# A change to a kernel

A Trainium2 kernel in Tile. Each change is traced through the code before it is run; then its result is given, and at the end why.

## The inputs

From the reference program:

~~~python
D_MODEL = 1024
BATCH = 1
SEQ = 256
DEPTH = 2
N_META = 16
D_CONV = 512
CONV_A_WIDTH = 3
DN_HEADS = 4
DN_HEAD_DIM = 128
DN_DIM = DN_HEADS * DN_HEAD_DIM
DN_CONV_WIDTH = 4
DN_CHUNK = 64
D_MIX = D_CONV + DN_DIM
IN_DIM = 3 * D_CONV + 4 * DN_DIM + 2 * DN_HEADS
SWA_HEADS = 16
SWA_KV_HEADS = 4
SWA_HEAD_DIM = 64
SWA_WINDOW = 128
SWA_BLOCK = 128
D_FF = 2816
FFN_CONV_WIDTH = 3
EPS = 1e-6
N_EVEN = (DEPTH + 1) // 2
N_ODD = DEPTH // 2
N_HEADS = 16
HEAD_DIM = D_MODEL // N_HEADS
D_FF_2 = 4 * D_MODEL
N_MIXERS = 2
N_A_LAYERS = (DEPTH + 1) // 2
N_B_LAYERS = DEPTH // 2
NUM_BUCKETS = 32
MAX_DISTANCE = 128
MOBA_BLOCK = 256
MOBA_TOPK = 3
MOBA_Q_CHUNK = 64
DSA_Q_LORA = 256
DSA_KV_LORA = 256
IDX_HEADS = 8
IDX_DIM = 64
DSA_TOPK_MAX = 256
DSA_Q_CHUNK = 128
DSA_IN_DIM = DSA_Q_LORA + DSA_KV_LORA + IDX_DIM + IDX_HEADS
NEG = -1e30
_drawn_inputs = setup_inputs
def setup_inputs(seed=0):
    out = dict(first_inputs(seed))
    for name, value in second_inputs(seed + 1).items():
        if name != "x":
            out[name + "_2"] = value
    return out
def setup_inputs(seed=0):
    import zlib
    import numpy as np
    out = dict(_drawn_inputs(seed))
    spreads = {}
    factors = {'swa_q_norm_w': 5.555,
     'swa_k_norm_w': 5.458,
     'swa_sinks': 8.0,
     'dsa_g_q_2': 3.002,
     'dsa_g_kv_2': 4.969}
    for name, (base, spread) in spreads.items():
        noise = np.random.default_rng([zlib.crc32(name.encode()), seed]).standard_normal(out[name].shape)
        drawn = base * np.exp(spread * noise) if base else spread * noise
        out[name] = __import__('jax').numpy.asarray(drawn.astype(out[name].dtype))
    for name, factor in factors.items():
        out[name] = (out[name] * factor).astype(out[name].dtype)
    return out
~~~

## The kernel

This version passes the check below. Parts that the changes do not touch are left out, as marked.

~~~python
import math
from contextlib import ExitStack
import concourse.bass as bass
import concourse.tile as tile
from concourse import mybir
from concourse._compat import with_exitstack
F32 = mybir.dt.float32
F32R = mybir.dt.float32r
BF16 = mybir.dt.bfloat16
I32 = mybir.dt.int32
AF = mybir.ActivationFunctionType
OP = mybir.AluOpType
AX = mybir.AxisListType
P = 128
D = 1024
NB = D // P
SEQ = 256
META = 16
T1 = META + SEQ
FF1 = 2816
NF1 = FF1 // P
FF2 = 4096
NF2 = FF2 // P
# ... lines 24 to 29 stand in the diff
    at = 0
    for name, n in sizes:
        table[name] = (at, n)
        at += n
    return at
N_SMALL = _columns(SMALL, [
    ("g", 72), ("wba", 64), ("wix", 64), ("a_log", 4), ("dt_bias", 4), ("conv_a", 12), ("dn_conv", 48),
    ("ffn_conv", 132), ("dn_norm", 1), ("qn", 1), ("kn", 1), ("gq", 2), ("gkv", 2), ("sinks", 16),
    ("smeta", 8), ("rel", 16),
])
N_CONST = _columns(CONST, [
# ... lines 41 to 47 stand in the diff
@with_exitstack
def kernel_body(
    ctx: ExitStack,
    tc: tile.TileContext,
    xT: bass.AP,
    small: bass.AP,
    const: bass.AP,
    w_mix: bass.AP,
    w_mix_out: bass.AP,
    swa_wq: bass.AP,
    swa_wk: bass.AP,
    swa_wv: bass.AP,
# ... lines 60 to 74 left out
):
    nc = tc.nc
    act = nc.scalar.activation
    keep = ctx.enter_context(tc.tile_pool(name="keep", bufs=1))
    wraw = ctx.enter_context(tc.tile_pool(name="wraw", bufs=3))
    wsplit = ctx.enter_context(tc.tile_pool(name="wsplit", bufs=3))
    work = ctx.enter_context(tc.tile_pool(name="work", bufs=3))
    tiny = ctx.enter_context(tc.tile_pool(name="tiny", bufs=4))
# ... lines 83 to 85 left out
    ps_st = ctx.enter_context(tc.tile_pool(name="ps_st", bufs=1, space=bass.MemoryType.PSUM))
# ... lines 87 to 91 left out
    xgh = keep.tile([P, NB, T1], F32R, name="xgh")
    xgl = keep.tile([P, NB, T1], F32R, name="xgl")
    ones = keep.tile([P, P], F32, name="ones")
    nc.gpsimd.memset(ones, 1.0)
    def S(name, *shape):
        a, n = SMALL[name]
        ap = sm[:, a:a + n]
        if len(shape) == 2:
            return ap.rearrange("p (a b) -> p a b", b=shape[1])
        if len(shape) == 3:
            return ap.rearrange("p (a b c) -> p a b c", b=shape[1], c=shape[2])
        return ap
    def load_const(pool, first, last):
        a, e = CONST[first][0], sum(CONST[last])
        t = pool.tile([P, e - a], F32, name=f"const_{first}")
        nc.scalar.dma_start(t, const[:, a:e])
        return lambda name: t[:, CONST[name][0] - a:sum(CONST[name]) - a]
    C = load_const(keep, "ident", "blk2")
    ident, blk2 = C("ident"), C("blk2")
    def mm_tile(name="mm"):
        return ps_mm.tile([P, 512], F32, name=name, tag="mm")
    def at_tile(name="at"):
        return ps_at.tile([P, 512], F32, name=name, tag="at")
# ... lines 115 to 122 left out
    def split(h, l, src):
        act(h, src, AF.Copy)
        nc.vector.tensor_sub(l, src, h.bitcast(F32))
    def linear(src, n_out, rhs, consume, T, step=0):
        nk = src.shape[0] // P
        kb = min(nk, 8)
        step = step or 2048 // kb // P * P
        for c in range(0, n_out * P, step):
            w = min(step, n_out * P - c)
            if nk == kb:
                h, l = load_w(src[:, c:c + w], kb, w)
                for m in range(w // P):
                    ps = mm_tile()
                    mm3(ps[:, :T], h, l, m, rhs, 0, kb, nk)
                    consume(c // P + m, ps[:, :T])
                continue
            pss = [mm_tile() for _ in range(w // P)]
            for k0 in range(0, nk, kb):
                kn = min(kb, nk - k0)
                h, l = load_w(src[k0 * P:(k0 + kn) * P, c:c + w], kn, w)
                for m in range(w // P):
                    mm3(pss[m][:, :T], h, l, m, rhs, k0, kn, nk)
                    if k0 + kn == nk:
                        consume(c // P + m, pss[m][:, :T])
# ... lines 147 to 152 left out
    def linear_tok(src, lhs, blocks, consume):
        nk = src.shape[0] // P
        step = 256
        wide = 2048 // nk // step * step
        for c0 in range(0, src.shape[1], wide):
            w = min(wide, src.shape[1] - c0)
            h, l = load_w(src[:, c0:c0 + w], nk, w)
            for c in range(0, w, step):
                for b in blocks:
                    ps = mm_tile()
                    rows = None
                    for k in range(nk):
                        xh, xl = lhs(k, b)
                        rows = xh.shape[1]
                        wh, wl = h[:, k, c:c + step], l[:, k, c:c + step]
                        for i, (x_, w_) in enumerate(((xh, wh), (xl, wh), (xh, wl))):
                            nc.tensor.matmul(ps[:rows, :step], x_, w_, start=(k == 0 and i == 0),
                                             stop=(k == nk - 1 and i == 2))
                    consume(b, c0 + c, ps[:rows, :step])
    def starts(T):
        return [0, P] if T == SEQ else [0, T - SEQ, T - P]
    def bcast_rows(dst_ps, col, T):
        for b, s in enumerate(starts(T)):
            n = (T - SEQ) if (T != SEQ and b == 0) else P
            nc.tensor.transpose(dst_ps[:, s:s + n], col(b, n), ident[:n, :n])
    class Norm:
# ... lines 179 to 181 left out
        def block(self, n):
            T = self.T
            src = xs[:, n, self.off:]
# ... lines 185 to 187 left out
            else:
                sq = work.tile([P, T1], F32, name="n_sq", tag="n_sq", bufs=2)
                act(sq[:, :T], src, AF.Square)
                nc.gpsimd.tensor_add(self.acc[:, :T], self.acc[:, :T], sq[:, :T])
            act(xgh[:, n, :T], src, AF.Copy, scale=g)
            nc.vector.scalar_tensor_tensor(xgl[:, n, :T], src, g, xgh[:, n, :T].bitcast(F32),
                                           op0=OP.mult, op1=OP.subtract)
        def finish(self):
            T = self.T
            st_ = starts(T)
            st = ps_st.tile([P, 512], F32, name="n_st", tag="st")
            for b, s in enumerate(st_):
                nc.tensor.matmul(st[:, b:b + 1], self.acc[:, s:s + P], ones[:, 0:1], start=True, stop=True)
            self.col = rsqrt_cols(st[:, :len(st_)], len(st_), 1.0 / D)
            ps = at_tile("n_bc")
# ... lines 203 to 210 stand in the diff
        for _ in range(3):
            nc.vector.tensor_mul(t, y, y)
            nc.vector.scalar_tensor_tensor(t, t, -0.5, a, op0=OP.mult, op1=OP.mult)
            nc.vector.scalar_tensor_tensor(y, t, 1.5, y, op0=OP.add, op1=OP.mult)
        return y
    def rhs_x(off=0, T=None):
        def f(k):
            e = T1 if T is None else off + T
            return xgh[:, k, off:e], xgl[:, k, off:e]
        return f
    def conv(dst, src, taps, T):
        n = len(taps)
        nc.vector.tensor_scalar(dst, src[:, n - 1:n - 1 + T], taps[n - 1], None, op0=OP.mult)
        for i in range(n - 2, -1, -1):
            nc.vector.scalar_tensor_tensor(dst, src[:, i:i + T], taps[i], dst, op0=OP.mult, op1=OP.add)
    def residual(norm, off, rb=None, x_off=0):
        T = T1 - x_off
        def consume(n, ps):
            dst = xs[:, n, x_off:]
            if rb is None:
                nc.vector.tensor_add(dst, dst, ps)
            else:
                t = work.tile([P, T1], F32, name="res", tag="res", bufs=2)
                nc.vector.tensor_mul(t[:, :T], ps, rb)
                nc.vector.tensor_add(dst, dst, t[:, :T])
            norm.block(n)
        return consume
    def even_mixer(norm, nxt):
        with ExitStack() as cx:
            pool = cx.enter_context(tc.tile_pool(name="em", bufs=1))
            em2 = cx.enter_context(tc.tile_pool(name="em2", bufs=2))
            C = load_const(pool, "tri", "lvl")
# ... lines 243 to 345 left out
                def consume(m, ps):
                    m += m0
                    t = em2.tile([P, 3 + T1], F32, name="cpad", tag="cpad")
                    nc.gpsimd.memset(t[:, 0:3], 0.0)
                    nc.vector.tensor_mul(t[:, 3:], ps, norm.rb)
                    cv = em2.tile([P, T1], F32, name="cv", tag="cv")
                    conv(cv, t, [dn_conv[:, m, i:i + 1] for i in range(4)], T1)
                    act(qkv[:, m], cv, AF.Silu)
# ... lines 354 to 424 left out
                Pm = em2.tile([P, nh, P], F32, name="Pm", tag=f"Pm{c}", bufs=1)
# ... lines 426 to 480 left out
                a = at_tile("oT")
# ... lines 482 to 500 left out
            a = at_tile("s0")
# ... lines 502 to 504 left out
            a = at_tile("om")
# ... lines 506 to 573 left out
    def conv_ffn(layer, norm, off, x_off, nxt):
# ... lines 575 to 578 left out
        with ExitStack() as cx:
            pool = cx.enter_context(tc.tile_pool(name=f"ff{layer}", bufs=1))
            p2 = cx.enter_context(tc.tile_pool(name=f"ff{layer}b", bufs=3))
            hh = pool.tile([P, NF1, Tv], F32R, name="hh")
            hl = pool.tile([P, NF1, Tv], F32R, name="hl")
            for c in range(0, NF1, 2):
                sg = {}
                def gate(m, ps):
# ... lines 587 to 589 left out
                    nc.vector.tensor_mul(t[:, pad:pad + Tg], ps, norm.rb[:, :Tg])
                    cv = p2.tile([P, T1], F32, name="fc", tag="fc")
                    conv(cv[:, :Tv], t, [taps[:, layer, c + m, i:i + 1] for i in range(3)], Tv)
                    sg[m] = p2.tile([P, T1], F32, name="fs", tag="fs")
                    act(sg[m][:, :Tv], cv[:, :Tv], AF.Silu)
                def val(m, ps):
                    t = p2.tile([P, T1], F32, name="fv", tag="fv")
                    nc.vector.tensor_mul(t[:, :Tv], ps, sg[m][:, :Tv])
                    split(hh[:, c + m], hl[:, c + m], t[:, :Tv])
                up = ffn_up[layer]
                linear(up[:, c * P:c * P + 256], 2, rhs_x(0, Tg), gate, Tg)
                linear(up[:, FF1 + c * P:FF1 + c * P + 256], 2, rhs_x(vo, Tv), val, Tv)
# ... lines 602 to 695 stand in the diff
                act(se, se, AF.Exp)
# ... lines 697 to 775 stand in the diff
        C = load_const(pool, "hot", "e32")
        lhs = pool.tile([33, 16], F32, name="rel33")
        nc.vector.tensor_add(lhs, S("rel")[0:33], C("e32")[0:33])
        ps = ps_st.tile([P, 512], F32, name="bv", tag="st")
        nc.tensor.matmul(ps[0:16, 0:383], lhs, C("hot")[0:33, 0:383], start=True, stop=True)
        bv = pool.tile([16, 383], F32, name="bvs")
        act(bv, ps[0:16, 0:383], AF.Copy, scale=-1.0)
        skew = dram.tile([16, P, 384], F32, name="skew")
# ... lines 784 to 793 stand in the diff
            a = at_tile("sc")
            q_ = qT[half * 64:(half + 1) * 64, h // 2]
            k_ = kT[half * 64:(half + 1) * 64, h // 2]
# ... lines 797 to 837 stand in the diff
            p2 = cx.enter_context(tc.tile_pool(name="mo2", bufs=2))
            qT = pool.tile([P, NB, SEQ], F32, name="qT")
            kT = pool.tile([P, NB, SEQ], F32, name="kT")
            V = pool.tile([P, 2, D], F32, name="V")
            oh = pool.tile([P, NB, SEQ], F32R, name="oh")
            ol = pool.tile([P, NB, SEQ], F32R, name="ol")
            rb = norm.rb[:, :SEQ]
            for c in range(4):
                linear(moba_qkv[:, c * 256:c * 256 + 256], 2, rhs_x(0, SEQ),
                       lambda m, ps: nc.vector.scalar_tensor_tensor(qT[:, c * 2 + m], ps, -0.125, rb,
                                                                    op0=OP.mult, op1=OP.mult), SEQ)
                linear(moba_qkv[:, D + c * 256:D + c * 256 + 256], 2, rhs_x(0, SEQ),
                       lambda m, ps: nc.vector.tensor_mul(kT[:, c * 2 + m], ps, rb), SEQ)
                linear_tok(moba_qkv[:, 2 * D + c * 256:2 * D + c * 256 + 256],
# ... lines 852 to 858 stand in the diff
        with ExitStack() as cx:
            pool = cx.enter_context(tc.tile_pool(name="ds", bufs=1))
            p2 = cx.enter_context(tc.tile_pool(name="ds2", bufs=2))
            rb = norm.rb[:, :SEQ]
            C = load_const(pool, "causal", "causal")
            early = pool.tile([P, 8, SEQ], F32, name="early", tag="oh")
            cs, qi = early[:, 0:4], early[:, 4:8]
# ... lines 866 to 868 left out
            st = {}
            def c_block(m0, gname):
                def consume(m, ps):
                    i = m0 + m
                    nc.vector.tensor_mul(cs[:, i], ps, rb)
                    sq = work.tile([P, T1], F32, name="csq", tag="n_sq", bufs=2)
                    act(sq[:, :SEQ], cs[:, i], AF.Square)
                    if m == 0:
                        st[m0] = p2.tile([P, SEQ], F32, name="cacc", tag="xb", bufs=3)
                        nc.gpsimd.tensor_copy(st[m0], sq[:, :SEQ])
                        return
                    nc.gpsimd.tensor_add(st[m0], st[m0], sq[:, :SEQ])
                    t = ps_st.tile([P, 512], F32, name="cst", tag="st")
                    for b in range(2):
                        nc.tensor.matmul(t[:, b:b + 1], st[m0][:, b * P:(b + 1) * P], ones[:, 0:1],
                                         start=True, stop=True)
                    r = rsqrt_cols(t[:, 0:2], 2, 1.0 / 256)
                    a = at_tile("cbc")
                    bcast_rows(a, lambda b, n: r[:, b:b + 1].to_broadcast([P, P]), SEQ)
                    for j in range(2):
                        nc.vector.scalar_tensor_tensor(cs[:, m0 + j], cs[:, m0 + j], S(gname)[:, j:j + 1],
                                                       a[:, :SEQ], op0=OP.mult, op1=OP.mult)
                        split(ch[:, m0 + j], cl[:, m0 + j], cs[:, m0 + j])
# ... lines 892 to 899 left out
            for b in range(2):
                for k in range(NB):
                    s = META + b * P
                    nc.tensor.matmul(wpv[:, b], xs[:, k, s:s + P], wg[:, k], start=(k == 0), stop=(k == NB - 1))
            wi = pool.tile([P, 2, 8], F32, name="wi")
            nc.vector.tensor_mul(wi, wpv, norm.col[:, 0:2, None].to_broadcast([P, 2, 8]))
            nc.vector.tensor_scalar(wi, wi, 8.0 ** -0.5 * 64.0 ** -0.5, None, op0=OP.mult)
            rq = lambda k: (ch[:, k], cl[:, k])
            rkv = lambda k: (ch[:, 2 + k], cl[:, 2 + k])
            linear(dsa_qi, 4, rq, lambda m, ps: act(qi[:, m], ps, AF.Copy), SEQ)
            sc = pool.tile([P, 384], F32, name="scr")
            spans = ((0, P), (P, 3 * P))
            for h in range(8):
                half = h % 2
                a = at_tile("isc")
                q_ = qi[half * 64:(half + 1) * 64, h // 2]
# ... lines 916 to 922 stand in the diff
                    nc.vector.scalar_tensor_tensor(sc[:, s:e], r[:, s:e], wi[:, t, h:h + 1], prev[:, s:e],
                                                   op0=OP.mult, op1=OP.add)
            for i in range(8):
                for s, e in spans:
                    m8 = tiny.tile([P, 8], F32, name="m8", tag="m8")
                    nc.vector.max(m8, sc[:, s:e])
                    nc.vector.match_replace(sc[:, s:e], m8, sc[:, s:e], -3.0 * BIG)
            sel = pool.tile([P, 384], F32, name="sel")
            nc.vector.tensor_scalar(sel, sc, -2.0 * BIG, BIG, op0=OP.is_gt, op1=OP.mult)
            qT = pool.tile([P, NB, SEQ], F32, name="qT")
            kT = pool.tile([P, NB, SEQ], F32, name="kT")
            V = pool.tile([P, 2, D], F32, name="V")
            linear(dsa_uq, NB, rq, lambda m, ps: act(qT[:, m], ps, AF.Copy, scale=-0.125), SEQ)
            linear(dsa_uk, NB, rkv, lambda m, ps: act(kT[:, m], ps, AF.Copy), SEQ)
            linear_tok(dsa_uv, lambda k, b: (ch[:, 2 + k, b * P:(b + 1) * P], cl[:, 2 + k, b * P:(b + 1) * P]),
                       range(2), lambda b, c, ps: act(V[:, b, c:c + 256], ps, AF.Copy))
            def extra(h):
                t = p2.tile([P, 384], F32, name="xb", tag="xb", bufs=3)
                nc.gpsimd.tensor_add(t[:, 0:P], nbias[:, h, P:], sel[:, 0:P])
                nc.gpsimd.tensor_add(t[:, P:], nbias[:, h], sel[:, P:])
                return t[:, 0:P], t[:, P:]
# ... lines 944 to 950 stand in the diff
        with ExitStack() as cx:
            pool = cx.enter_context(tc.tile_pool(name=f"ml{layer}", bufs=1))
            p2 = cx.enter_context(tc.tile_pool(name=f"ml{layer}b", bufs=3))
            hh = pool.tile([P, NF2, SEQ], F32R, name="hh")
            hl = pool.tile([P, NF2, SEQ], F32R, name="hl")
            def up(m, ps):
                r = p2.tile([P, SEQ], F32, name="mr", tag="mr")
                nc.vector.scalar_tensor_tensor(r, ps, 0.0, norm.rb[:, :SEQ], op0=OP.max, op1=OP.mult)
                t = p2.tile([P, SEQ], F32, name="mt", tag="mt")
                act(t, r, AF.Square)
                split(hh[:, m], hl[:, m], t)
            linear(mlp_up[layer], NF2, rhs_x(0, SEQ), up, SEQ)
            linear(mlp_down[layer], NB, lambda k: (hh[:, k], hl[:, k]), residual(nxt, 0, None, META), SEQ)
            nxt.finish()
    class Final(Norm):
        def block(self, n):
            src = xs[:, n, META:]
            if n == 0:
                act(self.acc[:, :SEQ], src, AF.Square)
            else:
                sq = work.tile([P, T1], F32, name="n_sq", tag="n_sq", bufs=2)
# ... lines 972 to 981 left out
    with tc.tile_pool(name="start", bufs=1) as p0:
# ... lines 983 to 1009 left out
    late2 = ctx.enter_context(tc.tile_pool(name="late2", bufs=1))
    nbias = late2.tile([P, 16, 256], F32, name="nbias")
    with tc.tile_pool(name="bias", bufs=1) as bpool:
# ... lines 1013 to 1031 left out
def _constants():
# ... lines 1033 to 1035 left out
    def put(name, val):
        s, n = CONST[name]
        a[:val.shape[0], s:s + n] = val
    same = i[:, None] // 32 == i[None, :] // 32
# ... lines 1040 to 1044 left out
    put("rep", (i[:META, None] == i[None, :] % 32))
    put("hmask", i[:, None] // 32 == np.arange(4)[None, :])
    put("blk2", i[:, None] // 64 == np.arange(2)[None, :])
    pair = (i[:, None] % 2 == 1) & (i[None, :] == i[:, None] - 1)
    put("pair", -1.0 * pair[:, 0::2])
    put("pairT", -1.0 * pair.T[:, 1::2])
    lv = []
    for l in range(1, LEVELS):
        b = 1 << l
        cols = i[(i // b) % 2 == 0]
        lv.append(i[:, None] // b == cols[None, :] // b + 1)
    put("lvl", np.concatenate(lv, 1))
    own = np.where(le.T, 0.0, BIG)
# ... lines 1058 to 1063 stand in the diff
    n = np.maximum(d, 0)
    large = 16 + (np.log(np.maximum(n, 1).astype(np.float32) / 16) / math.log(8.0) * 16).astype(np.int32)
    bucket = np.where(n < 16, n, np.minimum(large, 31))
    hot = np.zeros((33, 384))
    hot[:32, :383] = (np.arange(32)[:, None] == bucket[None, :]) & (d >= 0)[None, :]
    hot[32, :383] = np.where(d < 0, -BIG, 0.0)
    put("hot", hot)
    e32 = np.zeros((33, 16))
    e32[32] = 1.0
    put("e32", e32)
    full = np.zeros((P, P))
    put("causal", np.concatenate([-own, full, -own], 1))
    return a
def _layout(inp):
# ... lines 1078 to 1085 left out
    row = lambda v: np.broadcast_to(v[None, :], (P, v.shape[0]))
# ... lines 1087 to 1091 left out
    parts = dict(
# ... lines 1093 to 1098 left out
        qn=np.concatenate([f("swa_q_norm_w")[0]] * 2)[:, None],
        kn=np.concatenate([f("swa_k_norm_w")[0]] * 2)[:, None],
# ... lines 1101 to 1120 left out
def kernel(**inputs):
# ... lines 1122 to 1128 left out
    for name, a in _layout(inputs).items():
        a = _np.ascontiguousarray(a)
        arrays[f"in_{name}_dram"] = a
        args.append(nc.dram_tensor(f"in_{name}_dram", a.shape, _mybir.dt.from_np(a.dtype), kind="ExternalInput").ap())
    args.append(nc.dram_tensor("out_0_dram", (D, SEQ), _mybir.dt.float32, kind="ExternalOutput").ap())
# ... lines 1134 to 1137 left out
~~~

## The check

Each version is built for the chip and then run in the instruction-level simulator with its race detector on. The run must end, and the outputs must be finite and agree with the reference within bounds. A version can fail by a data race, a semaphore race, a deadlock, NaN or inf, wrong values, a read of memory that it has not written, or a refusal by the build. The simulator fills memory that was never written with NaN and refuses most reads of bytes that still belong to an earlier tile. Tile gives a tile its slot at its first write; tiles of one tag take their slots in the order in which the code first writes them, while other ready work may be reordered; a deadlock over slots is found when the kernel is built. The race detector takes semaphore waits and drains, with what follows from them, as order. Queue order serves between TensorE's matmuls and transposes, except in the row-tile case below; on another engine it does not order a compute instruction's write after an earlier compute instruction's read, whatever the distance. It also counts as data races, when nothing orders them, two engines on one PSUM bank and 32-partition quadrant, reads included; two matmuls from different row tiles of one tiling mode into one bank and quadrant; and two Pool instructions in which different Q7 cores both read or both write the same 16 partitions, the cores being counted from each operand's start partition. A wait on an engine's compute instruction covers its earlier compute instructions. Most reads of SBUF or PSUM bytes last written under another tensor's name are refused, padding included.

## Change 1, to the kernel above

~~~diff
--- before.py
+++ after.py
@@ -24,6 +24,7 @@
 EPS = 1e-6
 BIG = 1e30
 LEVELS = 7
+CAUSAL = ((0, P), (P, 3 * P))
 SMALL = {}
 CONST = {}
 def _columns(table, sizes):
@@ -41,7 +42,7 @@
     ("ident", 128), ("blk2", 2),
     ("tri", 128), ("triM", 128), ("blkM", 128), ("rep", 128), ("hmask", 4), ("pair", 64), ("pairT", 64),
     ("lvl", 64 * (LEVELS - 1)),
-    ("swa", 416), ("smm", 16),
+    ("swa", 416), ("smm", 16), ("vmh", 4),
     ("hot", 384), ("e32", 16),
     ("causal", 384),
 ])
@@ -203,8 +204,8 @@
             bcast_rows(ps, lambda b, n: self.col[:n, b:b + 1].to_broadcast([n, P]), T)
             self.rb = work.tile([P, T1], F32, name="n_rb", tag="n_rb", bufs=2)
             nc.vector.tensor_copy(self.rb[:, :T], ps[:, :T])
-    def rsqrt_cols(src, n, scale):
-        a, y, t = (tiny.tile([P, 16], F32, name=f"rs_{c}", tag=f"rs_{c}")[:, :n] for c in "ayt")
+    def rsqrt_cols(src, n, scale, rows=P):
+        a, y, t = (tiny.tile([P, 16], F32, name=f"rs_{c}", tag=f"rs_{c}")[:rows, :n] for c in "ayt")
         nc.vector.tensor_scalar(a, src, scale, EPS, op0=OP.mult, op1=OP.add)
         nc.vector.tensor_scalar(t.bitcast(I32), a.bitcast(I32), 1, None, op0=OP.logical_shift_right)
         nc.vector.tensor_scalar(y.bitcast(I32), t.bitcast(I32), -1.0, float(0x5F3759DF), op0=OP.mult, op1=OP.add)
@@ -602,94 +603,137 @@
             linear(ffn_down[layer], NB, lambda k: (hh[:, k], hl[:, k]),
                    residual(nxt, x_off, norm.rb[:, vo:Tg], x_off), Tv)
             nxt.finish()
-    def out_transposed(oh, ol, o_tok, m0, t0):
-        a = at_tile("oT")
-        for m in range(2):
-            for t in range(2):
-                nc.tensor.transpose(a[:, (m * 2 + t) * P:(m * 2 + t + 1) * P], o_tok[:, t, m * P:(m + 1) * P], ident)
+    def weigh(p2, L, rd, spans, first, vblocks, oh, ol, m0, t0):
+        for g in range(4):
+            for t, (s, e) in enumerate(spans):
+                nc.vector.tensor_scalar(L[:, g, s:e], L[:, g, s:e], rd[:, t * 4 + g:t * 4 + g + 1], None, op0=OP.mult)
+        PT = []
+        for g in range(4):
+            a = at_tile("pT")
+            (s0, e0), (s1, e1) = spans
+            for i, s in enumerate((s0, s1, s1 + P)):
+                nc.tensor.transpose(a[:, i * P:(i + 1) * P], L[:, g, s:s + P], ident)
+            pt = p2.tile([P, 384], F32, name="pt", tag="pt", bufs=4)
+            if g % 2:
+                act(pt, a[:, :384], AF.Copy)
+            else:
+                nc.vector.tensor_copy(pt, a[:, :384])
+            PT.append(pt)
+        o = at_tile("pv")
+        for pr in range(2):
+            c = pr * SEQ
+            if first:
+                first(o[:, c:c + SEQ], pr)
+            for b, (q0, w) in enumerate(((0, SEQ), (P, P))):
+                for half in range(2):
+                    nc.tensor.matmul(o[half * 64:(half + 1) * 64, c + q0:c + SEQ], vblocks(pr * 2 + half, b),
+                                     PT[pr * 2 + half][:, b * SEQ:b * SEQ + w],
+                                     start=(b == 0 and not first), stop=(b == 1))
         dst = slice(t0, t0 + SEQ)
-        split(oh[:, m0:m0 + 2, dst], ol[:, m0:m0 + 2, dst], a.rearrange("p (m i) -> p m i", i=SEQ))
+        split(oh[:, m0:m0 + 2, dst], ol[:, m0:m0 + 2, dst], o.rearrange("p (m i) -> p m i", i=SEQ))
     def swa_mixer(norm, nxt):
         with ExitStack() as cx:
             pool = cx.enter_context(tc.tile_pool(name="sw", bufs=1))
             p2 = cx.enter_context(tc.tile_pool(name="sw2", bufs=2))
-            C = load_const(pool, "swa", "smm")
+            C = load_const(pool, "swa", "vmh")
             kT = pool.tile([P, 2, 2, T1], F32, name="kT")
-            qT = pool.tile([P, NB, T1], F32, name="qT")
-            V = pool.tile([P, 3, 256], F32, name="V")
-            qw = pool.tile([P, 1], F32, name="qw")
-            nc.vector.tensor_scalar(qw, S("qn"), -0.125, None, op0=OP.mult)
+            qT = pool.tile([P, NB, 2 + SEQ], F32, name="qT")
+            V = pool.tile([P, 2, 256], F32, name="V")
+            M0 = META - 2
+            kw = pool.tile([P, 1], F32, name="kw")
+            nc.vector.scalar_tensor_tensor(kw, S("qn"), -0.125, S("kn"), op0=OP.mult, op1=OP.mult)
             nsink = pool.tile([P, 16], F32, name="nsink")
             nc.vector.tensor_scalar(nsink, S("sinks"), -1.0, None, op0=OP.mult)
             nsm = pool.tile([P, 8], F32, name="nsm")
             nc.vector.tensor_scalar(nsm, S("smeta"), -1.0, None, op0=OP.mult)
-            def normed(src, base, w, put):
-                pend = []
-                def consume(m, ps):
-                    s_ = p2.tile([P, T1], F32, name="hs", tag="hs", bufs=4)
-                    nc.vector.tensor_mul(s_, ps, norm.rb)
-                    sq = work.tile([P, T1], F32, name="hsq", tag="n_sq", bufs=2)
-                    act(sq, s_, AF.Square)
-                    if not pend:
-                        pend.append(ps_st.tile([P, 512], F32, name="hst", tag="st"))
-                    i = len(pend) - 1
-                    for b, s in enumerate(starts(T1)):
-                        nc.tensor.matmul(pend[0][:, b * 4 + i * 2:b * 4 + i * 2 + 2], sq[:, s:s + P], blk2,
-                                         start=True, stop=True)
-                    pend.append((m, s_))
-                    if len(pend) == 3:
-                        r = rsqrt_cols(pend[0][:, 0:12], 12, 1.0 / 64)
-                        rx = p2.tile([P, 3, 2, P], F32, name="rx", tag="rx")
-                        act(rx.rearrange("p b i (h d) -> p (b i h) d", d=64),
-                            r[:, 0:12, None].to_broadcast([P, 12, 64]), AF.Copy)
-                        for i, (mm, ss) in enumerate(pend[1:]):
-                            ps2 = at_tile("hbc")
-                            bcast_rows(ps2, lambda b, n: rx[:n, b, i], T1)
-                            put(mm, ss, ps2[:, :T1])
-                        pend.clear()
-                return consume
-            def put_k(m, s_, b_):
-                w = S("kn")
-                nc.vector.scalar_tensor_tensor(kT[:, 0, m], s_, w, b_, op0=OP.mult, op1=OP.mult)
-                nc.vector.scalar_tensor_tensor(kT[0:64, 1, m], s_[64:128], w[64:128], b_[64:128],
-                                               op0=OP.mult, op1=OP.mult)
-                nc.vector.scalar_tensor_tensor(kT[64:128, 1, m], s_[0:64], w[0:64], b_[0:64],
-                                               op0=OP.mult, op1=OP.mult)
-            def put_q(m, s_, b_):
-                nc.vector.scalar_tensor_tensor(qT[:, m], s_, qw, b_, op0=OP.mult, op1=OP.mult)
-            linear(swa_wk, 2, rhs_x(), normed(None, 0, None, put_k), T1)
-            tb = [(0, META), (META, P), (META + P, P)]
-            linear_tok(swa_wv, lambda k, b: (xgh[:, k, tb[b][0]:tb[b][0] + tb[b][1]],
-                                             xgl[:, k, tb[b][0]:tb[b][0] + tb[b][1]]), range(3),
-                       lambda b, c, ps: act(V[:tb[b][1], b, c:c + 256], ps, AF.Copy,
-                                            scale=norm.col[:tb[b][1], b:b + 1]))
+            r2 = pool.tile([P, 2], F32, name="r2")
+            nc.vector.tensor_mul(r2, norm.col[:, 1:3], norm.col[:, 1:3])
+            ks, kst = [], ps_st.tile([P, 512], F32, name="kst", tag="st")
+            def k_block(m, ps):
+                s_ = p2.tile([P, T1], F32, name="ks", tag="ks")
+                nc.vector.tensor_mul(s_, ps, norm.rb)
+                sq = work.tile([P, T1], F32, name="ksq", tag="n_sq", bufs=2)
+                act(sq, s_, AF.Square)
+                for b, s in enumerate(starts(T1)):
+                    nc.tensor.matmul(kst[:, b * 4 + m * 2:b * 4 + m * 2 + 2], sq[:, s:s + P], blk2,
+                                     start=True, stop=True)
+                ks.append(s_)
+            linear(swa_wk, 2, rhs_x(), k_block, T1)
+            vT = pool.tile([P, 2, T1], F32, name="vT")
+            linear(swa_wv, 2, rhs_x(), lambda m, ps: nc.vector.tensor_mul(vT[:, m], ps, norm.rb), T1)
+            kr = rsqrt_cols(kst[:, 0:12], 12, 1.0 / 64)
+            kx = pool.tile([P, 3, 2, P], F32, name="kx")
+            act(kx.rearrange("p b m (h d) -> p (b m h) d", d=64), kr[:, 0:12, None].to_broadcast([P, 12, 64]), AF.Copy)
+            for m, s_ in enumerate(ks):
+                a = at_tile("kbc")
+                bcast_rows(a, lambda b, n: kx[:n, b, m], T1)
+                nc.vector.scalar_tensor_tensor(kT[:, 0, m], s_, kw, a[:, :T1], op0=OP.mult, op1=OP.mult)
+                for d_, s0 in ((0, 64), (64, 0)):
+                    act(kT[d_:d_ + 64, 1, m], kT[s0:s0 + 64, 0, m], AF.Copy)
+            a = at_tile("vt")
+            for b in range(2):
+                for m in range(2):
+                    nc.tensor.transpose(a[:, b * 256 + m * P:b * 256 + (m + 1) * P],
+                                        vT[:, m, META + b * P:META + (b + 1) * P], ident)
+            act(V.rearrange("p b d -> p (b d)"), a, AF.Copy)
+            vm4 = pool.tile([P, 2, 4, META], F32, name="vm4")
+            nc.gpsimd.tensor_copy(vm4, vT[:, :, None, 0:META].to_broadcast([P, 2, 4, META]))
+            a = at_tile("vmt")
+            for m in range(2):
+                nc.tensor.transpose(a[0:64, m * P:(m + 1) * P], vm4[:, m].rearrange("p a b -> p (a b)"), ident)
+            Vm = pool.tile([META, 256], F32, name="Vm")
+            act(Vm, a[0:META, 0:256], AF.Copy)
+            VmB = pool.tile([64, 4, 4, 64], F32, name="VmB")
+            nc.vector.tensor_mul(VmB, a[0:64, 0:256].rearrange("p (k d) -> p k d", d=64)[:, :, None]
+                                 .to_broadcast([64, 4, 4, 64]),
+                                 C("vmh")[0:64, None, :, None].to_broadcast([64, 4, 4, 64]))
             oh = pool.tile([P, NB, 2 + SEQ], F32R, name="oh")
             ol = pool.tile([P, NB, 2 + SEQ], F32R, name="ol")
             mask = C("swa")
             def key(kv, half):
                 return kT[half * 64:(half + 1) * 64, 0 if kv % 2 == half else 1, kv // 2]
-            def group(kv):
+            def queries(kv):
+                st = ps_st.tile([P, 512], F32, name="qst", tag="st")
+                def consume(m, ps):
+                    act(qT[:, kv * 2 + m], ps, AF.Copy)
+                    sq = work.tile([P, T1], F32, name="qsq", tag="n_sq", bufs=2)
+                    act(sq[:, :SEQ], ps[:, 2:], AF.Square)
+                    for t in range(2):
+                        nc.tensor.matmul(st[:, t * 4 + m * 2:t * 4 + m * 2 + 2], sq[:, t * P:(t + 1) * P], blk2,
+                                         start=True, stop=True)
+                linear(swa_wq[:, kv * 256:(kv + 1) * 256], 2, rhs_x(M0), consume, 2 + SEQ)
+                ss = tiny.tile([P, 8], F32, name="qss", tag="qss")
+                nc.vector.tensor_mul(ss.rearrange("p (t g) -> p t g", g=4),
+                                     st[:, 0:8].rearrange("p (t g) -> p t g", g=4),
+                                     r2[:, :, None].to_broadcast([P, 2, 4]))
+                r = rsqrt_cols(ss, 8, 1.0 / 64)
+                f = tiny.tile([P, 8], F32, name="qf", tag="qf")
+                nc.vector.tensor_mul(f.rearrange("p (t g) -> p t g", g=4), r.rearrange("p (t g) -> p t g", g=4),
+                                     norm.col[:, 1:3, None].to_broadcast([P, 2, 4]))
+                return f
+            def scores(kv, f):
+                L = p2.tile([P, 4, 416], F32, name="L", tag="L")
                 nm = tiny.tile([P, 8], F32, name="nm", tag="nm")
                 sums = tiny.tile([P, 8], F32, name="sums", tag="sums")
-                Ps = []
                 for g in range(4):
                     h = kv * 4 + g
                     half = h % 2
                     a = at_tile("sc")
                     k_ = key(kv, half)
                     q_ = qT[half * 64:(half + 1) * 64, h // 2]
-                    nc.tensor.matmul(a[:, 0:144], q_[:, META:META + P], k_[:, 0:144], start=True, stop=True)
-                    nc.tensor.matmul(a[:, 144:416], q_[:, META + P:], k_, start=True, stop=True)
-                    L = p2.tile([P, 416], F32, name="L", tag="L", bufs=6)
+                    nc.tensor.matmul(a[:, 0:144], q_[:, 2:2 + P], k_[:, 0:144], start=True, stop=True)
+                    nc.tensor.matmul(a[:, 144:416], q_[:, 2 + P:], k_, start=True, stop=True)
                     for t, (s, e) in enumerate(((0, 144), (144, 416))):
                         i = t * 4 + g
-                        nc.vector.tensor_tensor_reduce(L[:, s:e], a[:, s:e], mask[:, s:e], 1.0, nsink[:, h:h + 1],
-                                                       op0=OP.add, op1=OP.min, accum_out=nm[:, i:i + 1])
+                        nc.vector.tensor_tensor_reduce(L[:, g, s:e], a[:, s:e], mask[:, s:e], f[:, i:i + 1],
+                                                       nsink[:, h:h + 1], op0=OP.add, op1=OP.min,
+                                                       accum_out=nm[:, i:i + 1])
                     for t, (s, e) in enumerate(((0, 144), (144, 416))):
                         i = t * 4 + g
-                        act(L[:, s:e], L[:, s:e], AF.Exp, bias=nm[:, i:i + 1], scale=-1.0,
+                        act(L[:, g, s:e], L[:, g, s:e], AF.Exp, bias=nm[:, i:i + 1], scale=-1.0,
                             accum_out=sums[:, i:i + 1])
-                    Ps.append(L)
+                return L, nm, sums
+            def mix(kv, L, nm, sums):
                 se = tiny.tile([P, 8], F32, name="se", tag="se")
                 nmv, sev = (t.rearrange("p (t g) -> p t g", g=4) for t in (nm, se))
                 nc.vector.tensor_sub(sev, nmv, nsink[:, None, kv * 4:kv * 4 + 4].to_broadcast([P, 2, 4]))
@@ -697,79 +741,82 @@
                 nc.vector.tensor_add(sums, sums, se)
                 rd = tiny.tile([P, 8], F32, name="rd", tag="rd")
                 nc.vector.reciprocal(rd, sums)
-                o_tok = p2.tile([P, 2, 256], F32, name="o_tok", tag="o_tok")
-                vk = V[:, :, kv * 64:(kv + 1) * 64]
-                for t, base, blocks in ((0, 0, 2), (1, 144, 3)):
-                    PT = []
-                    for b in range(blocks):
-                        a = at_tile("pT")
-                        s = base + (0, META, META + P)[b]
-                        n = META if b == 0 else P
-                        for g in range(4):
-                            nc.tensor.transpose(a[:n, g * P:(g + 1) * P], Ps[g][:, s:s + n], ident)
-                        pt = p2.tile([P, 4, P], F32, name="pt", tag="pt", bufs=4)
-                        if b == 2:
-                            act(pt[:n].rearrange("p g i -> p (g i)"), a[:n], AF.Copy)
-                        else:
-                            nc.vector.tensor_copy(pt[:n].rearrange("p g i -> p (g i)"), a[:n])
-                        PT.append((pt, n))
-                    o = at_tile("pv")
-                    for g in range(4):
-                        for b, (pt, n) in enumerate(PT):
-                            nc.tensor.matmul(o[:, g * 64:(g + 1) * 64], pt[:n, g], vk[:n, b], start=(b == 0),
-                                             stop=(b == blocks - 1))
-                    nc.vector.tensor_mul(o_tok[:, t].rearrange("p (g d) -> p g d", d=64),
-                                         o[:, 0:256].rearrange("p (g d) -> p g d", d=64),
-                                         rd[:, t * 4:t * 4 + 4, None].to_broadcast([P, 4, 64]))
-                out_transposed(oh, ol, o_tok, kv * 2, 2)
+                Pm = p2.tile([P, 2, 4, META], F32, name="Pm", tag="Pm")
+                for t, s in enumerate((0, 144)):
+                    nc.vector.tensor_mul(Pm[:, t], L[:, :, s:s + META],
+                                         rd[:, t * 4:t * 4 + 4, None].to_broadcast([P, 4, META]))
+                a = at_tile("pmT")
+                for t in range(2):
+                    nc.tensor.transpose(a[0:64, t * P:(t + 1) * P], Pm[:, t].rearrange("p g j -> p (g j)"), ident)
+                pmt = p2.tile([64, SEQ], F32, name="pmt", tag="pmt")
+                act(pmt, a[0:64, 0:SEQ], AF.Copy)
+                def first(o, pr):
+                    nc.tensor.matmul(o, VmB[:, kv, pr * 2:pr * 2 + 2].rearrange("p a d -> p (a d)"), pmt,
+                                     start=True, stop=False)
+                weigh(p2, L, rd, ((META, 144), (144 + META, 416)), first,
+                      lambda g, b: V[:, b, kv * 64:(kv + 1) * 64], oh, ol, kv * 2, 2)
+            def meta():
+                qm = pool.tile([P, NB, 2], F32, name="qm")
+                nc.vector.tensor_mul(qm, qT[:, :, 0:2], norm.rb[:, None, M0:META].to_broadcast([P, NB, 2]))
+                sqm = pool.tile([P, NB, 2], F32, name="sqm")
+                nc.vector.tensor_mul(sqm, qm, qm)
+                qm, sqm = (t.rearrange("p m i -> p (m i)") for t in (qm, sqm))
+                st = ps_st.tile([P, 512], F32, name="mst", tag="st")
+                for kv in range(4):
+                    nc.tensor.matmul(st[0:4, kv * 2:kv * 2 + 2], sqm[:, kv * 4:kv * 4 + 4], blk2, start=True, stop=True)
+                fm = rsqrt_cols(st[0:4, 0:8], 8, 1.0 / 64, 4)
+                Lm = pool.tile([4, 4, 2, META], F32, name="Lm")
+                for half in range(2):
+                    a = at_tile("ms")
+                    for kv in range(4):
+                        nc.tensor.matmul(a[0:4, kv * META:(kv + 1) * META],
+                                         qm[half * 64:(half + 1) * 64, kv * 4:kv * 4 + 4],
+                                         key(kv, half)[:, 0:META], start=True, stop=True)
+                    nc.vector.tensor_mul(Lm[:, :, half], a[0:4, 0:64].rearrange("p (k j) -> p k j", j=META),
+                                         fm.rearrange("p (k h) -> p k h", h=2)[:, :, half:half + 1]
+                                         .to_broadcast([4, 4, META]))
+                Lv = Lm.rearrange("p k h j -> p (k h) j")
+                nc.vector.tensor_add(Lv, Lv, C("smm")[0:4, None, :].to_broadcast([4, 8, META]))
+                nmm = pool.tile([4, 8], F32, name="nmm")
+                nc.vector.tensor_reduce(nmm, Lv, axis=AX.X, op=OP.min)
+                nc.vector.tensor_tensor(nmm, nmm, nsm[0:4], op=OP.min)
+                nc.vector.tensor_sub(Lv, Lv, nmm[:, :, None].to_broadcast([4, 8, META]))
+                act(Lv, Lv, AF.Exp, scale=-1.0)
+                dnm = pool.tile([4, 8], F32, name="dnm")
+                nc.vector.tensor_reduce(dnm, Lv, axis=AX.X, op=OP.add)
+                esm = pool.tile([4, 8], F32, name="esm")
+                nc.vector.tensor_sub(esm, nmm, nsm[0:4])
+                act(esm, esm, AF.Exp)
+                nc.vector.tensor_add(dnm, dnm, esm)
+                rdm = pool.tile([4, 8], F32, name="rdm")
+                nc.vector.reciprocal(rdm, dnm)
+                a = at_tile("mpT")
+                for i in range(8):
+                    nc.tensor.transpose(a[0:META, i * 4:i * 4 + 4], Lv[:, i], ident[0:4, 0:4])
+                pm = pool.tile([META, 8, 4], F32, name="pm")
+                nc.vector.tensor_copy(pm.rearrange("p a b -> p (a b)"), a[0:META, 0:32])
+                a = at_tile("mpv")
+                for kv in range(4):
+                    for half in range(2):
+                        i = kv * 2 + half
+                        nc.tensor.matmul(a[0:4, i * 64:(i + 1) * 64], pm[:, i], Vm[:, kv * 64:(kv + 1) * 64],
+                                         start=True, stop=True)
+                om = pool.tile([4, 8, 64], F32, name="om")
+                nc.vector.tensor_mul(om, a[0:4].rearrange("p (a d) -> p a d", d=64),
+                                     rdm[:, :, None].to_broadcast([4, 8, 64]))
+                a = at_tile("moT")
+                for kv in range(4):
+                    nc.tensor.transpose(a[:, kv * 4:kv * 4 + 4],
+                                        om[:, kv * 2:kv * 2 + 2].rearrange("p a d -> p (a d)"), ident[0:4, 0:4])
+                split(oh[:, :, 0:2], ol[:, :, 0:2], a[:, 0:16].rearrange("p (m i) -> p m i", i=2))
+            f = queries(0)
             for kv in range(4):
-                linear(swa_wq[:, kv * 256:(kv + 1) * 256], 2, rhs_x(),
-                       normed(None, 0, None, lambda m, s_, b_, kv=kv: put_q(kv * 2 + m, s_, b_)), T1)
-                group(kv)
-            qm = pool.tile([P, 16], F32, name="qm")
-            nc.gpsimd.tensor_copy(qm.rearrange("p (m i) -> p m i", i=2), qT[:, :, META - 2:META])
-            Lm = pool.tile([4, 4, 2, META], F32, name="Lm")
-            for half in range(2):
-                a = at_tile("ms")
-                for kv in range(4):
-                    nc.tensor.matmul(a[0:4, kv * META:(kv + 1) * META],
-                                     qm[half * 64:(half + 1) * 64, kv * 4:kv * 4 + 4],
-                                     key(kv, half)[:, 0:META], start=True, stop=True)
-                nc.vector.tensor_add(Lm[:, :, half], a[0:4, 0:64].rearrange("p (k j) -> p k j", j=META),
-                                     C("smm")[0:4, None, :].to_broadcast([4, 4, META]))
-            Lv = Lm.rearrange("p k h j -> p (k h) j")
-            nmm = pool.tile([4, 8], F32, name="nmm")
-            nc.vector.tensor_reduce(nmm, Lv, axis=AX.X, op=OP.min)
-            nc.vector.tensor_tensor(nmm, nmm, nsm[0:4], op=OP.min)
-            nc.vector.tensor_sub(Lv, Lv, nmm[:, :, None].to_broadcast([4, 8, META]))
-            act(Lv, Lv, AF.Exp, scale=-1.0)
-            dnm = pool.tile([4, 8], F32, name="dnm")
-            nc.vector.tensor_reduce(dnm, Lv, axis=AX.X, op=OP.add)
-            esm = pool.tile([4, 8], F32, name="esm")
-            nc.vector.tensor_sub(esm, nmm, nsm[0:4])
-            act(esm, esm, AF.Exp)
-            nc.vector.tensor_add(dnm, dnm, esm)
-            rdm = pool.tile([4, 8], F32, name="rdm")
-            nc.vector.reciprocal(rdm, dnm)
-            a = at_tile("mpT")
-            for i in range(8):
-                nc.tensor.transpose(a[0:META, i * 4:i * 4 + 4], Lv[:, i], ident[0:4, 0:4])
-            pm = pool.tile([META, 8, 4], F32, name="pm")
-            nc.vector.tensor_copy(pm.rearrange("p a b -> p (a b)"), a[0:META, 0:32])
-            a = at_tile("mpv")
-            for kv in range(4):
-                for half in range(2):
-                    i = kv * 2 + half
-                    nc.tensor.matmul(a[0:4, i * 64:(i + 1) * 64], pm[:, i], V[0:META, 0, kv * 64:(kv + 1) * 64],
-                                     start=True, stop=True)
-            om = pool.tile([4, 8, 64], F32, name="om")
-            nc.vector.tensor_mul(om, a[0:4].rearrange("p (a d) -> p a d", d=64),
-                                 rdm[:, :, None].to_broadcast([4, 8, 64]))
-            a = at_tile("moT")
-            for kv in range(4):
-                nc.tensor.transpose(a[:, kv * 4:kv * 4 + 4],
-                                    om[:, kv * 2:kv * 2 + 2].rearrange("p a d -> p (a d)"), ident[0:4, 0:4])
-            split(oh[:, :, 0:2], ol[:, :, 0:2], a[:, 0:16].rearrange("p (m i) -> p m i", i=2))
+                S_ = scores(kv, f)
+                if kv < 3:
+                    f = queries(kv + 1)
+                else:
+                    meta()
+                mix(kv, *S_)
             linear(swa_wo, NB, lambda k: (oh[:, k], ol[:, k]), residual(nxt, 0, None, META - 2), 2 + SEQ)
             nxt.finish()
     def build_bias(pool):
@@ -784,10 +831,10 @@
         nc.scalar.dma_start(skew[:, :, 0:383], bv[:, None, :].to_broadcast([16, P, 383]))
         win = bass.AP(tensor=skew.tensor, offset=skew.offset + 127, ap=[[383, P], [P * 384, 16], [1, 256]])
         nc.scalar.dma_start(nbias, win)
-    def causal_group(p2, c, qT, kT, V, oh, ol, extra):
+    def causal_scores(p2, c, qT, kT, extra):
         nm = tiny.tile([P, 8], F32, name="nm", tag="nm")
         sums = tiny.tile([P, 8], F32, name="sums", tag="sums")
-        Ps = []
+        L = p2.tile([P, 4, 384], F32, name="L", tag="L")
         for g in range(4):
             h = c * 4 + g
             half = h % 2
@@ -797,41 +844,18 @@
             nc.tensor.matmul(a[:, 0:P], q_[:, 0:P], k_[:, 0:P], start=True, stop=True)
             nc.tensor.matmul(a[:, P:3 * P], q_[:, P:], k_, start=True, stop=True)
             add = extra(h)
-            L = p2.tile([P, 384], F32, name="L", tag="L", bufs=5)
-            for t, (s, e) in enumerate(((0, P), (P, 3 * P))):
+            for t, (s, e) in enumerate(CAUSAL):
                 i = t * 4 + g
-                nc.vector.tensor_tensor_reduce(L[:, s:e], a[:, s:e], add[t], 1.0, 3.0e38,
+                nc.vector.tensor_tensor_reduce(L[:, g, s:e], a[:, s:e], add[t], 1.0, 3.0e38,
                                                op0=OP.add, op1=OP.min, accum_out=nm[:, i:i + 1])
-            for t, (s, e) in enumerate(((0, P), (P, 3 * P))):
+            for t, (s, e) in enumerate(CAUSAL):
                 i = t * 4 + g
-                act(L[:, s:e], L[:, s:e], AF.Exp, bias=nm[:, i:i + 1], scale=-1.0, accum_out=sums[:, i:i + 1])
-            Ps.append(L)
+                act(L[:, g, s:e], L[:, g, s:e], AF.Exp, bias=nm[:, i:i + 1], scale=-1.0, accum_out=sums[:, i:i + 1])
+        return L, sums
+    def causal_mix(p2, c, V, oh, ol, L, sums):
         rd = tiny.tile([P, 8], F32, name="rd", tag="rd")
         nc.vector.reciprocal(rd, sums)
-        o_tok = p2.tile([P, 2, 256], F32, name="o_tok", tag="o_tok")
-        for t, base, blocks in ((0, 0, 1), (1, P, 2)):
-            PT = []
-            for b in range(blocks):
-                a = at_tile("pT")
-                s = base + b * P
-                for g in range(4):
-                    nc.tensor.transpose(a[:, g * P:(g + 1) * P], Ps[g][:, s:s + P], ident)
-                pt = p2.tile([P, 4, P], F32, name="pt", tag="pt", bufs=4)
-                if b == 1:
-                    act(pt.rearrange("p g i -> p (g i)"), a, AF.Copy)
-                else:
-                    nc.vector.tensor_copy(pt.rearrange("p g i -> p (g i)"), a)
-                PT.append(pt)
-            o = at_tile("pv")
-            for g in range(4):
-                h = c * 4 + g
-                for b, pt in enumerate(PT):
-                    nc.tensor.matmul(o[:, g * 64:(g + 1) * 64], pt[:, g], V[:, b, h * 64:(h + 1) * 64],
-                                     start=(b == 0), stop=(b == blocks - 1))
-            nc.vector.tensor_mul(o_tok[:, t].rearrange("p (g d) -> p g d", d=64),
-                                 o[:, 0:256].rearrange("p (g d) -> p g d", d=64),
-                                 rd[:, t * 4:t * 4 + 4, None].to_broadcast([P, 4, 64]))
-        out_transposed(oh, ol, o_tok, c * 2, 0)
+        weigh(p2, L, rd, CAUSAL, None, lambda g, b: V[:, b, (c * 4 + g) * 64:(c * 4 + g + 1) * 64], oh, ol, c * 2, 0)
     def moba_mixer(norm, nxt):
         with ExitStack() as cx:
             pool = cx.enter_context(tc.tile_pool(name="mo", bufs=1))
@@ -852,7 +876,8 @@
                            lambda k, b: (xgh[:, k, b * P:(b + 1) * P], xgl[:, k, b * P:(b + 1) * P]), range(2),
                            lambda b, cc, ps: act(V[:, b, c * 256 + cc:c * 256 + cc + 256], ps, AF.Copy,
                                                  scale=norm.col[:, b:b + 1]))
-                causal_group(p2, c, qT, kT, V, oh, ol, lambda h: (nbias[:, h, P:], nbias[:, h]))
+                S_ = causal_scores(p2, c, qT, kT, lambda h: (nbias[:, h, P:], nbias[:, h]))
+                causal_mix(p2, c, V, oh, ol, *S_)
             linear(moba_o, NB, lambda k: (oh[:, k], ol[:, k]), residual(nxt, 0, None, META), SEQ)
             nxt.finish()
     def dsa_mixer(norm, nxt):
@@ -916,7 +941,7 @@
                 k_ = ki[half * 64:(half + 1) * 64]
                 nc.tensor.matmul(a[:, 0:P], q_[:, 0:P], k_[:, 0:P], start=True, stop=True)
                 nc.tensor.matmul(a[:, P:3 * P], q_[:, P:], k_, start=True, stop=True)
-                r = p2.tile([P, 384], F32, name="irl", tag="L", bufs=5)
+                r = p2.tile([P, 384], F32, name="irl", tag="irl", bufs=3)
                 act(r, a[:, :384], AF.Relu)
                 for t, (s, e) in enumerate(spans):
                     prev = sc if h else C("causal")
@@ -944,7 +969,8 @@
             oh = pool.tile([P, NB, SEQ], F32R, name="oh", tag="oh")
             ol = pool.tile([P, NB, SEQ], F32R, name="ol")
             for c in range(4):
-                causal_group(p2, c, qT, kT, V, oh, ol, extra)
+                S_ = causal_scores(p2, c, qT, kT, extra)
+                causal_mix(p2, c, V, oh, ol, *S_)
             linear(dsa_o, NB, lambda k: (oh[:, k], ol[:, k]), residual(nxt, 0, None, META), SEQ)
             nxt.finish()
     def mlp(layer, norm, nxt):
@@ -1058,6 +1084,7 @@
     prev = np.where(le.T, BIG, 0.0)
     zero = np.zeros((P, META))
     put("swa", np.concatenate([zero, own, zero, prev, own], 1))
+    put("vmh", i[:64, None] // META == np.arange(4)[None, :])
     r = np.arange(4)
     put("smm", np.where(np.arange(META)[None, :] <= META - 2 + r[:, None] % 2, 0.0, BIG))
     d = 255 - np.arange(383)
~~~

### Trace

**Step 1, the hunks.**
- `CAUSAL` names the two query-block spans. `CONST` gains `("vmh", 4)`, filled by a new `put`.
- `rsqrt_cols` gains `rows`, slicing the `rs_a`, `rs_y`, `rs_t` tiles (tiny, 4 slots).
- `out_transposed` becomes `weigh`: it scales `L`, transposes per head into `pt`, and accumulates P·V already transposed in one `pv` bank.
- `swa_mixer`: new K, V and meta-V preparation; queries stay raw and `f` scales the logits; the meta part becomes `meta()`; tags `ks`, `L`, `Pm`, `pmt`, `qss`, `qf`, and `st` tiles `kst`, `qst`, `mst`.
- `causal_group` splits into `causal_scores` and `causal_mix`. MoBA and DSA call both. `irl` gets its own tag.

**Step 2, `weigh` indices.** For `CAUSAL`, the transposed column blocks are `(0, 128, 256)`: query block 0 × key block 0, query 1 × key 0, query 1 × key 1. So `PT[:, 0:256]` is key block 0 over all 256 queries, and `PT[:, 256:384]` is key block 1 over queries 128..255. At b=0 the output columns are `c..c+256`; at b=1 they are `c+128..c+256`, width 128. Widths agree. For swa the blocks are 16, 160 and 288, ending at 416, which match the `(META,144)` and `(144+META,416)` spans. Head g lands on partitions `(g%2)*64` of block `m0+g//2`, the layout `qT` uses too. The scale column `rd[:, t*4+g]` matches the order of `sums`.

**Step 3, accumulation bits in `pv`.** Could one `start` destroy another open group? With no `first`, pr=0 runs b=0 half 0 (quadrants 0,1, start), b=0 half 1 (quadrants 2,3, start), then both b=1 accumulate. The halves own different quadrants, and the Trainium skill's PSUM page puts the zero region at the bank times the quadrants written. The pr=1 start clears bits over the whole bank after pr=0 has ended; data stays. With `first`, its M=128 matmul sets bits on columns `c..c+256` in all quadrants, and `start=(b == 0 and not first)` is False, so the rest add. Sound.

**Step 4, row tiles there.** `first` has K=64 from partition 0; the others have K=128. They are different tiling modes, and no two distinct row tiles of one mode share the bank. In `scores` each g has its own `a`, and in `meta` each half has its own `a`, so row halves 0 and 64 never share a tile. That closes the row-tile question.

**Step 5, K path.** `kst` columns are `b*4+m*2+h`, 12 in all, and `kx` expands them in the order (b m h). `bcast_rows` uses 16 rows for b=0 and 128 for b=1,2. `kw` is −0.125·qn·kn; both weights repeat over the two 64-row halves, so folding the q weight into K leaves the dot product the same. The ACT copies shift 64 rows between 0 and 64 to build `kT[:,1]`, all 128 rows. `ks` has two slots for two tiles. Correct.

**Step 6, V path.** `vT` is `[128,2,272]`, tokens along columns. Transposes fill `a[:, b*256+m*128 ...]`, all 512 columns, so `V` is fully written. `vm4` repeats the 16 meta tokens four times on GpSimd, SBUF to SBUF. The transpose gives 64 rows (g,j) by 256 features. `VmB[(g,j),kv,g',d]` keeps g=g' through `vmh`, whose rows 0..63 are put and loaded by `load_const(pool, "swa", "vmh")`. The multiply has one PSUM and one SBUF input with three free dims. `Pm` transposed has rows (g,j), so `first` yields P_meta·V_meta per head. `weigh` leaves the meta columns unscaled and `Pm` applies `rd` to them once. Each weight is normalised once.

**Step 7, query path.** `rhs_x(14)` covers columns 14..272, 258 wide, matching `qT`. Raw sums of squares times `r2` equal normalised sums; `f = r*col` restores both factors. `norm.col[:, 1:3]` are tokens 16..143 and 144..271, the blocks of `sq`. In `tensor_tensor_reduce` the scale is now `f[:, i:i+1]`. Mask values are 0 or 1e30 and f is positive, so the result survives whether scaling comes before or after the add: masked logits stay huge and exponentiate to 0. Two fp32 `[P,1]` pointers are a legal pair for VectorE, as the Trainium skill's scalar-operand page says they need one dtype. Whether the builder's `scale` argument takes a pointer is not printed; no printed line refuses it.

**Step 8, slot life of `norm.col`.** It is the `y` tile of an earlier `rsqrt_cols`, tag `rs_y`, 4 slots, and is now read until `queries(3)`. First writes after it: `kr`, q0, q1, q2, q3, `fm`. Would q2 have to take the slot of `norm.col`? Under fixed rotation it would, and q2's `f` multiply, which reads `norm.col`, would wait behind it: a deadlock. But slots come from a free pool, and `kr` is released once `kx` is written, so q2 can take that slot. One long-lived tile leaves three for short ones. This closes on free-pool allocation, with a remaining doubt.

**Step 9, other slots.** `st` has one buffer: `kst` is last read by `rsqrt_cols` before qst's first write; each `qst` is consumed by the `ss` multiply before the next; `mst` follows `queries(3)`. `L` has two slots, one live at a time across `queries(kv+1)`. `pt` has four, all used in one `weigh`. No cycle over slots here.

**Step 10, meta.** `queries(3)` runs before `meta()`, so `qT[:, :, 0:2]` is written for all 8 blocks. Rows are m_local*2+i, which agrees with `r % 2` in `smm`. `fm` is `[4,8]` in (kv, half) order and is applied accordingly. `Vm` is rows 0..15, the first copy of the meta tokens. `oh[:, :, 0:2]` comes from `meta`, columns 2..258 from `weigh`. Full coverage.

**Step 11, space.** Swa frees about 32 KiB (hs, rx, old L, o_tok, pt) and adds about 33.5 KiB. DSA grows 3 KiB per partition: 23040 against 19968 bytes. MoBA shrinks. The total cannot be formed from the printed lines.

**Step 12, weighing.** No arithmetic, flag or index fault was found. The remaining risks are the long life of `norm.col` (D), the pointer scale, and space (H). The riskiest new access is the `norm.col` read in `queries(3)`, closed by free-pool reuse of `kr`'s `rs_y` slot. The forecast is a pass.

Verdict before the run: it passes the check (chance of passing: 77 in 100).

### Result

The version passed the check.

## Why change 1 passed

A near version failed with a data race:

~~~text
PsumBankConflict: PSUM bank conflict (core 0): PE WRITE(pv_4940) and the earlier PE WRITE(pv_4940) both use PSUM bank 4, partitions 0-31, and nothing orders them: the earlier instruction is PE instruction #3086 and engine PE is only synchronized with PE instructions through #3065. PSUM collision: two Tensor Engine matmuls from different row tiles (stationary operands at SBUF partitions 0 and 32, tiling mode 32x128) write the same PSUM bank quadrant (partitions 0-127 and 0-127) without ordering. The PE array runs different row tiles of one tiling mode concurrently; on trn2 this is NRT error 1004 (PSUM_COLLISION) at 4 or more fp32 columns per matmul and silently wrong sums at 1-2 columns.
[cut]
~~~

From that version to this one:

~~~diff
--- before.py
+++ after.py
@@ -43,5 +43,5 @@
     ("tri", 128), ("triM", 128), ("blkM", 128), ("rep", 128), ("hmask", 4), ("pair", 64), ("pairT", 64),
     ("lvl", 64 * (LEVELS - 1)),
-    ("swa", 416), ("smm", 16), ("vmh", 2),
+    ("swa", 416), ("smm", 16), ("vmh", 4),
     ("hot", 384), ("e32", 16),
     ("causal", 384),
@@ -684,8 +684,8 @@
             Vm = pool.tile([META, 256], F32, name="Vm")
             act(Vm, a[0:META, 0:256], AF.Copy)
-            VmB = pool.tile([64, 4, 2, 64], F32, name="VmB")
+            VmB = pool.tile([64, 4, 4, 64], F32, name="VmB")
             nc.vector.tensor_mul(VmB, a[0:64, 0:256].rearrange("p (k d) -> p k d", d=64)[:, :, None]
-                                 .to_broadcast([64, 4, 2, 64]),
-                                 C("vmh")[0:64, None, :, None].to_broadcast([64, 4, 2, 64]))
+                                 .to_broadcast([64, 4, 4, 64]),
+                                 C("vmh")[0:64, None, :, None].to_broadcast([64, 4, 4, 64]))
             oh = pool.tile([P, NB, 2 + SEQ], F32R, name="oh")
             ol = pool.tile([P, NB, 2 + SEQ], F32R, name="ol")
@@ -752,6 +752,6 @@
                 act(pmt, a[0:64, 0:SEQ], AF.Copy)
                 def first(o, pr):
-                    r = slice(pr * 32, pr * 32 + 32)
-                    nc.tensor.matmul(o, VmB[r, kv].rearrange("p a d -> p (a d)"), pmt[r], start=True, stop=False)
+                    nc.tensor.matmul(o, VmB[:, kv, pr * 2:pr * 2 + 2].rearrange("p a d -> p (a d)"), pmt,
+                                     start=True, stop=False)
                 weigh(p2, L, rd, ((META, 144), (144 + META, 416)), first,
                       lambda g, b: V[:, b, kv * 64:(kv + 1) * 64], oh, ol, kv * 2, 2)
@@ -1085,5 +1085,5 @@
     zero = np.zeros((P, META))
     put("swa", np.concatenate([zero, own, zero, prev, own], 1))
-    put("vmh", i[:64, None] // META % 2 == np.arange(2)[None, :])
+    put("vmh", i[:64, None] // META == np.arange(4)[None, :])
     r = np.arange(4)
     put("smm", np.where(np.arange(META)[None, :] <= META - 2 + r[:, None] % 2, 0.0, BIG))
~~~

The riskiest place is the `pv` bank in `weigh`: for each kv it takes two `first` matmuls, on columns 0:256 and 256:512, and the eight V matmuls, over all four quadrants.

The line that keeps it right is `nc.tensor.matmul(o, VmB[:, kv, pr * 2:pr * 2 + 2].rearrange("p a d -> p (a d)"), pmt,`. Both `pr` trips contract partitions 0 to 63, and zeros from `vmh` select the two heads, so one row tile serves both. The V matmuls contract all 128 rows, a different mode.

The near version picked heads by partition: `r = slice(pr * 32, pr * 32 + 32)`. Its two `first` calls had stationary operands at 0 and 32, which is the message's "SBUF partitions 0 and 32, tiling mode 32x128" on `pv_4940`. These two calls are the pair: the diff that cures the fault changes no other matmul. Disjoint columns did not help: the rule counts bank and quadrant.

The rule comes from the message and the check's text. The Trainium skill's PSUM page agrees that different row tiles may not access one bank at the same time, and that two from one tiling mode raise error 1004. The other three hunks widen `vmh` and `VmB` from two to four heads for this form.

On a chip. No chip run of this version is shown, and a pass in the simulator leaves that open.

The trace in hindsight. The forecast was right. Step 4 decided it: `first` has "K=64 from partition 0", and no two row tiles of one mode share the bank; step 6 closes the values with the `vmh` zeros. Step 12 named the `norm.col` read as the riskiest access, while the near run broke in `pv`, which step 4 had closed.

Recounted: 32768 bytes freed in swa, 23040 against 19968 in DSA.

The pass settles the doubts for build and simulator: the builder takes `f[:, i:i+1]` as scale, the space fits, and the four `rs_y` slots do not deadlock. Steps 7 and 8 rested on unseen builder behaviour, and step 11 left its total open.

To carry over. When small matmuls accumulate into a PSUM bank shared by several groups, list the start partition and row count of every stationary operand: two row tiles of one tiling mode in one bank and quadrant conflict even on disjoint columns when only queue order separates them. Selecting heads with zeros in one common row tile avoids it.
